# A change to a kernel

A Trainium2 kernel in raw Bass. Each change is traced through the code before it is run; then its result is given, and at the end why.

## The inputs

From the reference program:

~~~python
D_MODEL = 1024
BATCH = 1
SEQ = 256
DEPTH = 2
N_MIXERS = 2
D_PLE = 256
D_FF = 2816
RMS_EPS = 1e-6
SSD_EXPAND = 2
SSD_D_INNER = SSD_EXPAND * D_MODEL
SSD_HEAD_DIM = 64
SSD_HEADS = SSD_D_INNER // SSD_HEAD_DIM
SSD_GROUPS = 8
SSD_D_STATE = 128
SSD_CONV = 5
SSD_CHUNK = 128
SSD_BC = SSD_GROUPS * SSD_D_STATE
SSD_CONV_DIM = SSD_D_INNER + 4 * SSD_BC
SSD_IN_DIM = SSD_D_INNER + SSD_CONV_DIM + 2 * SSD_HEADS
GRID_W = 64
NA_HEAD_DIM = 64
NA_HEADS = D_MODEL // NA_HEAD_DIM
NA_WIN_ROWS = 8
NA_WIN_COLS = 16
NA_QBLOCK_COLS = 16
NA_KBLOCK_COLS = NA_QBLOCK_COLS + NA_WIN_COLS
NA_RPB_ROWS = 2 * NA_WIN_ROWS - 1
NA_RPB_COLS = 2 * NA_WIN_COLS - 1
N_SSD_LAYERS = (DEPTH + 1) // 2
N_NA_LAYERS = DEPTH // 2
DEPTH_2 = 1
HEAD_DIM = 64
N_HEADS_SB = 8
N_HEADS_FOX = 8
N_HEADS_MOBA = 8
BRANCH_WIDTH = 8 * HEAD_DIM
N_BRANCH = 3
D_FF_2 = 4 * D_MODEL
Q_BLOCK = 128
MOBA_BLOCK = 256
MOBA_TOPK = 3
MOBA_Q_CHUNK = 32
NEG_INF = -1e30
FORGET_BIAS_INIT = 2.0
def setup_inputs(seed=0):
    out = dict(first_inputs(seed))
    for name, value in second_inputs(seed + 1).items():
        if name != "x":
            out[name + "_2"] = value
    return out
def setup_inputs(seed=0):
    import zlib
    import numpy as np
    out = dict(_drawn_inputs(seed))
    spreads = {}
    factors = {'ffn1_norm': 4.668,
     'ffn2_norm': 7.13,
     'ple_norm': 27.648,
     'ple_post_norm': 21.557,
     'ssd_d': 7.285,
     'ssd_norm': 4.05,
     'na_q_norm': 24.889,
     'na_k_norm': 28.426,
     'na_rpb': 64.0,
     'norm_mix_2': 7.272,
     'norm_mlp_2': 17.704,
     'norm_final_2': 7.432,
     'b_forget_2': 2.8}
    for name, (base, spread) in spreads.items():
        noise = np.random.default_rng([zlib.crc32(name.encode()), seed]).standard_normal(out[name].shape)
        drawn = base * np.exp(spread * noise) if base else spread * noise
        out[name] = __import__('jax').numpy.asarray(drawn.astype(out[name].dtype))
    for name, factor in factors.items():
        out[name] = (out[name] * factor).astype(out[name].dtype)
    return out
~~~

## The kernel

This version passes the check below. Parts that the changes do not touch are left out, as marked.

~~~python
from contextlib import ExitStack
import numpy as np
import concourse.bass as bass
from concourse import mybir
F32 = mybir.dt.float32
F32R = mybir.dt.float32r
ALU = mybir.AluOpType
ACT = mybir.ActivationFunctionType
AX = mybir.AxisListType.X
P = 128
D = 1024
EPS = 1e-6
BIG = 1e30
NRAW, NSPL = 4, 3
TILE = 2048
C_ID, C_U, C_LO, C_SU, C_SL, C_NLO = (128 * i for i in range(6))
C_REL = 768
C_CM = C_REL + 384
C_NA = C_CM + 128
C_ONE = C_NA + 64
C_NEG = C_ONE + 1
C_HALF = C_NEG + 1
NCST = C_HALF + 2
NORMS = ["ffn1_norm", "mix_norm", "ffn2_norm", "ple_norm"]
PR_N = 0
PR_MIX2, PR_MLP2 = 64, 72
PR_SSD = 80
PR_CW = 96
PR_CB = PR_CW + 240
PR_QN = PR_CB + 48
PR_KN = PR_QN + 1
NPRM = PR_KN + 1
# ... lines 33 to 53 left out
class Queue:
    def __init__(self, name):
        self.name, self.items, self.count = name, [], 0
    def __call__(self, fn, *waits, inc=True):
        self.items.append((fn, [w for w in waits if w is not None], inc))
        if inc:
            self.count += 1
        return (self.name, self.count)
    def emit(self, eng, sems):
        met = {}
        for fn, waits, inc in self.items:
            for name, value in waits:
                if met.get(name, 0) < value:
                    eng.wait_ge(sems[name], value)
                    met[name] = value
            done = fn()
            if inc:
                done.then_inc(sems[self.name], 1)
def program(nc, dr, mem, banks, order):
    T, V, A, G = Queue("T"), Queue("V"), Queue("A"), Queue("G")
    S, AD = Queue("S"), A
    sems_used = {}
    found = []
    def mm(out, lhsT, rhs, *w, start, stop, inc=False, skip=False):
        return T(lambda: nc.tensor.matmul(out, lhsT, rhs, start=start, stop=stop, skip_group_check=skip), *w, inc=inc)
    def tr(out, in_, *w, inc=False):
        return T(lambda: nc.tensor.transpose(out, in_, ident), *w, inc=inc)
    def act(out, in_, func, *w, **kw):
        return A(lambda: nc.scalar.activation(out, in_, func, **kw), *w)
    def tt(q, out, a, b, op, *w):
        e = nc.vector if q is V else nc.gpsimd
        return q(lambda: e.tensor_tensor(out, a, b, op), *w)
    def ts(q, out, a, s1, s2, op0, op1, *w):
        e = nc.vector if q is V else nc.gpsimd
        if op1 is None:
            return q(lambda: e.tensor_scalar(out, a, s1, None, op0), *w)
        return q(lambda: e.tensor_scalar(out, a, s1, s2, op0, op1), *w)
    def stt(out, a, s, b, op0, op1, *w):
        return V(lambda: nc.vector.scalar_tensor_tensor(out, a, s, b, op0, op1), *w)
    def f(x):
        return x.bitcast(F32)
    def dma(q, name, out, in_, *w):
        e = nc.sync if q is S else nc.scalar if q is A else nc.gpsimd
        sems_used[name] = sems_used.get(name, 0) + 16
        q(lambda: e.dma_start(out, in_).then_inc(dr["sems"][name], 16), *w, inc=False)
        return (name, sems_used[name])
    cst, prm, hwb = mem["cst"], mem["prm"], mem["hwb"]
# ... lines 101 to 106 left out
    half = cst[:, C_HALF:C_HALF + 2]
    U, LO = cst[:, C_U:C_U + P], cst[:, C_LO:C_LO + P]
    SU, SL, NLO = cst[:, C_SU:C_SU + P], cst[:, C_SL:C_SL + P], cst[:, C_NLO:C_NLO + P]
    bf = [[] for _ in range(8)]
    class Rot:
        def __init__(self, *ids):
            self.ids, self.i = ids, 0
        def get(self):
            b = self.ids[self.i % len(self.ids)]
            self.i += 1
            return b
    xsrc = dr["x"].rearrange("a (t p) d -> p (a t) d", p=P)
    xin = [dma(S, ("d_x", "d_x1")[t], h[:, t, :], xsrc[:, t, :]) for t in range(2)]
    cin = dma(A, "d_c", cst[:, :], dr["cst"])
# ... lines 121 to 126 left out
    class Stream:
        def __init__(self):
            self.taken = self.split_n = self.dma_n = 0
            self.landed, self.hi_t, self.lo_t, self.rel = {}, {}, {}, {}
            self.pool_lo = False
        def load(self, n):
            if order is None or n >= len(order):
                return
            pieces, a, b = order[n]
            slot = mem["raw"][:, n % NRAW, 0:a * b].rearrange("p (a b) -> p a b", a=a)
            w = [self.hi_t[n - NRAW], self.lo_t[n - NRAW]] if n >= NRAW else []
            c = 0
            for src in pieces:
                wd = src.shape[2]
                tok = dma(S, f"d_w{n % NRAW}", slot[:, :, c:c + wd], src, *w)
                c += wd
            self.landed[n] = tok
        def split(self, n):
            pieces, a, b = order[n]
            raw = mem["raw"][:, n % NRAW, 0:a * b]
            hi, lo = mem["whi"][:, n % NSPL, 0:a * b], mem["wlo"][:, n % NSPL, 0:a * b]
            free = self.rel.get(n - NSPL)
            self.hi_t[n] = act(hi, raw, ACT.Identity, self.landed[n], free)
            self.lo_t[n] = tt(G if self.pool_lo else V, lo, raw, f(hi), ALU.subtract, self.hi_t[n], free)
            self.load(n + NRAW)
        def take(self, pieces, a, b, hold=False):
            n = self.taken
            self.taken += 1
            if order is None:
                found.append((pieces, a, b))
                n = 0
                v = lambda m: mem[m][:, 0, 0:a * b].rearrange("p (a b) -> p a b", a=a)
                return n, v("whi"), v("wlo"), []
            self.ahead(n + NSPL - hold)
            v = lambda m: mem[m][:, n % NSPL, 0:a * b].rearrange("p (a b) -> p a b", a=a)
            return n, v("whi"), v("wlo"), [self.hi_t[n], self.lo_t[n]]
        def ahead(self, n):
            while order is not None and self.split_n < min(n, len(order)):
                self.split(self.split_n)
                self.split_n += 1
        def done(self, n, tok):
            self.rel[n] = tok
    W = Stream()
    def wsrc(w, k0, nk, c0, nc_):
        return w[k0 * P:(k0 + nk) * P, c0:c0 + nc_].rearrange("(k p) c -> p k c", p=P)
    def featmajor(out, hi, lo, j, rhi, rlo, nk, *w):
        for k in range(nk):
            wk = list(w) if k == 0 else []
            mm(out, hi[:, k, j:j + P], rhi[:, k, :], *wk, start=k == 0, stop=False)
            mm(out, hi[:, k, j:j + P], rlo[:, k, :], start=False, stop=False)
            last = mm(out, lo[:, k, j:j + P], rhi[:, k, :], start=False, stop=k == nk - 1, inc=k == nk - 1)
        return last
    def featmajor_first(outs, hi, lo, rhi, rlo, nk, xw, *w):
# ... lines 180 to 186 left out
        toks = []
# ... lines 188 to 191 left out
        return toks
    def tokmajor(outs, hi, lo, xhi, xlo, k0, nk, first, final, *w, xw=None, ends=None):
        last = None
        if ends is not None:
            for t in range(2):
                a = 0
                for c, o in enumerate(outs[t]):
                    z = a + o.shape[1]
                    for k in range(nk):
                        xh, xl = xhi[:, k0 + k, t * P:(t + 1) * P], xlo[:, k0 + k, t * P:(t + 1) * P]
                        wk = list(w) if t + c + k == 0 else []
                        e = k == nk - 1
                        mm(o, xh, hi[:, k, a:z], *wk, xw[k][0] if xw else None, start=first and k == 0, stop=False)
                        mm(o, xh, lo[:, k, a:z], start=False, stop=False)
                        last = mm(o, xl, hi[:, k, a:z], xw[k][1] if xw else None, start=False, stop=final and e, inc=e)
                    ends[t].append(last)
                    a = z
            return last
        order_kt = [(k, t) for k in range(nk) for t in range(2)]
        for i, (k, t) in enumerate(order_kt):
            xh, xl = xhi[:, k0 + k, t * P:(t + 1) * P], xlo[:, k0 + k, t * P:(t + 1) * P]
            nco = len(outs[t])
            wid = [o.shape[1] for o in outs[t]]
            off = [sum(wid[:i]) for i in range(nco)]
            wk = list(w) if i == 0 else []
            wl = []
            if xw is not None:
                wk.append(xw[k][0])
                wl.append(xw[k][1])
            s0 = first and k == 0
            s1 = final and k == nk - 1
            for c in range(nco):
                mm(outs[t][c], xh, hi[:, k, off[c]:off[c] + wid[c]], *(wk if c == 0 else []), start=s0, stop=False)
            for c in range(nco):
                mm(outs[t][c], xh, lo[:, k, off[c]:off[c] + wid[c]], start=False, stop=False)
            for c in range(nco):
                e = k == nk - 1 and t == 1 and c == nco - 1
                last = mm(outs[t][c], xl, hi[:, k, off[c]:off[c] + wid[c]], *wl, start=False, stop=s1, inc=e)
        return last
    ss, ms, rs = st[:, 0:4], st[:, 4:6], st[:, 6:8]
    xn = mem["xn"]
    xnfree = [None]
    def rstd(h_tok):
        out = []
        for t in range(2):
            for c in range(2):
                k = slice(c * 512, (c + 1) * 512)
                a = act(xn[:, t, k], h[:, t, k], ACT.Square, h_tok[t][c], xnfree[0], scale=1.0 / 32, accum_out=ss[:, 2 * t + c:2 * t + c + 1])
            b = ts(V, ms[:, t:t + 1], ss[:, 2 * t:2 * t + 1], ss[:, 2 * t + 1:2 * t + 2], EPS, ALU.add, ALU.add, a)
            out.append(tt(G, rs[:, t:t + 1], ms[:, t:t + 1], half[:, t:t + 1], ALU.pow, b, cin))
        return out
    def parts(b, hi, lo, k0, gcol, *w):
        bank = banks[b]
        src = [bank[:, j * 256:j * 256 + 256] for j in range(2)]
        g = [prm[:, gcol + j:gcol + j + 1] for j in range(2)]
        for j in range(2):
            e1 = act(hi[:, k0 + j, :], src[j], ACT.Identity, *w, scale=g[j])
        toks = []
        for j in range(2):
            e2 = stt(lo[:, k0 + j, :], src[j], g[j], f(hi[:, k0 + j, :]), ALU.mult, ALU.subtract, e1)
            toks.append([e1, e2])
        bf[b] = [e2]
        return toks
    def norm_T(h_tok, gcol, hT_free, bs=(4, 5, 6, 7), ahead=0):
        r = rstd(h_tok)
        last = {}
        for t in range(2):
            x = [ts(V, xn[:, t, c * 512:(c + 1) * 512], h[:, t, c * 512:(c + 1) * 512], rs[:, t:t + 1], None, ALU.mult, None, r[t])
                 for c in range(2)]
            for i, b in enumerate(bs):
                for j in range(2):
                    k = 2 * i + j
                    last[b] = tr(banks[b][:, j * 256 + t * P:j * 256 + t * P + P], xn[:, t, k * P:(k + 1) * P],
                                 x[k // 4], cin, *(bf[b] if t + j == 0 else []), inc=t + j == 2)
        W.ahead(ahead)
        toks = []
        for i, b in enumerate(bs):
            toks += parts(b, hThi, hTlo, 2 * i, gcol + 2 * i, last[b], pin, hT_free)
        xnfree[0] = last[bs[3]]
        return toks
    ftmp, fa = mem["ftmp"], mem["fa"]
    acc = [[banks[4 + 2 * t + c] for c in range(2)] for t in range(2)]
    accb = [[4 + 2 * t + c for c in range(2)] for t in range(2)]
    hT_free = [None]
    aT_free = {}
    fa_free, ft_free = {}, {}
    nchunk = [0]
    def residual(ends, scalar, h_tok, base=4, *w):
        out = [[], []]
        for t in range(2):
            for c in range(2):
                o, k = banks[base + 2 * t + c], slice(c * 512, (c + 1) * 512)
                e = stt(h[:, t, k], o, scalar[t] if isinstance(scalar, list) else scalar, h[:, t, k], ALU.mult, ALU.add,
                        ends[t][c], h_tok[t][c], *w)
                bf[base + 2 * t + c] = [e]
                out[t].append(e)
        return out
    def ffn(h_tok, gcol, w_up, w_down, chunks, gated, after=None, ahead=0):
        xw = norm_T(h_tok, gcol, hT_free[0], (0, 1, 2, 3) if after else (4, 5, 6, 7), ahead)
        aft = after() if after else None
        rot = Rot(0, 1, 2, 3)
        act_tok = {}
        nf = w_down.shape[0]
        for c in range(chunks + 1):
            if c < chunks:
                slot = nchunk[0] % 3
                nchunk[0] += 1
                pe = {}
                bs = [rot.get(), rot.get()]
                for half_ in range(2):
                    col = half_ * nf + c * 256 if gated else (c * 2 + half_) * 256
                    n, hi, lo, w = W.take([wsrc(w_up, 0, 8, col, 256)], 8, 256)
                    outs = []
                    for j in range(2):
                        b, q = (bs[j], half_) if gated else (bs[half_], j)
                        outs.append((b, banks[b][:, q * 256:q * 256 + 256], bf[b] if q == 0 else []))
                    if c + half_ == 0:
                        pe[0, 0], pe[0, 1] = featmajor_first(outs, hi, lo, hThi, hTlo, 8, xw, *w)
                    else:
                        for j, (b, o, bw) in enumerate(outs):
                            pe[half_, j] = featmajor(o, hi, lo, j * P, hThi, hTlo, 8, *w, *bw)
                    W.done(n, pe[half_, 1])
                    hT_free[0] = pe[half_, 1]
                act_tok[c] = []
                if gated:
                    for j in range(2):
                        b, i = bs[j], j
                        e0 = act(ftmp[:, i, :], banks[b][:, 0:256], ACT.Silu, pe[1, j], ft_free.get(i))
                        e1 = tt(V, fa[:, i, 0:256], banks[b][:, 256:512], ftmp[:, i, :], ALU.mult, e0, pe[1, j], fa_free.get(i))
                        ft_free[i] = e1
# ... lines 322 to 338 left out
            if c >= 1:
                p = c - 1
                wid = 1 if gated else 2
                for q in range(wid):
# ... lines 343 to 349 left out
                    fw = sum((bf[b] for bb in accb for b in bb), []) if p == 0 and q == 0 else []
                    ends = [[], []] if fin_ else None
                    last = tokmajor(acc, hi, lo, xh, xl, 0, 2, p == 0 and q == 0, fin_, *w, *fw, xw=act_tok[p][2 * q:2 * q + 2], ends=ends)
                    W.done(n, last)
                aT_free[sl if gated else ("m", p % 2)] = aT_free["last"] = last
        return residual(ends, 0.5 if gated else 1.0, h_tok), aft
    def ple_first(i, free, row_free, base):
        pT, pThi, pTlo, pp, row = (mem[x] for x in (f"pT{i}", f"pThi{i}", f"pTlo{i}", "pp", "row"))
        ld = dma(S, "d_pt", pT[:, :, :], dr["pT"][i], *free)
        lr = dma(S, "d_row", row[:, :], dr["ple_post_norm"][i:i + 1, :].partition_broadcast(P), row_free)
        e1 = act(pThi[:, :, :], pT[:, :, :], ACT.Identity, ld, *free)
        e2 = tt(V, pTlo[:, :, :], pT[:, :, :], f(pThi[:, :, :]), ALU.subtract, e1, *free)
        n, hi, lo, w = W.take([wsrc(dr["ple_w_proj"][i], 0, 2, 0, D)], 2, D)
        outs = [[banks[base + 2 * t + c] for c in range(2)] for t in range(2)]
        fw = sum((bf[base + x] for x in range(4)), [])
        last = tokmajor(outs, hi, lo, pThi, pTlo, 0, 2, True, True, *w, *fw, e1, e2)
        W.done(n, last)
        def after():
            sp, mp, rp = st[:, 8:12], st[:, 12:14], st[:, 14:16]
            for t in range(2):
                for c in range(2):
                    o = pp[:, t, c * 512:(c + 1) * 512]
                    a = act(o, outs[t][c], ACT.Square, last, scale=1.0 / 32, accum_out=sp[:, 2 * t + c:2 * t + c + 1])
                    b = tt(V, o, outs[t][c], row[:, c * 512:(c + 1) * 512], ALU.mult, a, lr)
                    bf[base + 2 * t + c] = [b]
                m = ts(V, mp[:, t:t + 1], sp[:, 2 * t:2 * t + 1], sp[:, 2 * t + 1:2 * t + 2], EPS, ALU.add, ALU.add, a)
                r = tt(G, rp[:, t:t + 1], mp[:, t:t + 1], half[:, t:t + 1], ALU.pow, m)
            return b, r
        return after
    def ple_second(i, h_tok, first):
        pp, sg, rp = mem["pp"], mem["sg"], st[:, 14:16]
        xw = norm_T(h_tok, PR_N + 8 * (4 * i + 3), hT_free[0], (0, 1, 2, 3))
        outs = [[banks[4 + 2 * t + c] for c in range(2)] for t in range(2)]
        out = [[], []]
        for c in range(2):
            for k in range(2):
                n, hi, lo, w = W.take([wsrc(dr["ple_w_gate"][i], 4 * k, 4, c * 512, 512)], 4, 512, c + k == 2)
                fw = bf[4 + c] + bf[6 + c] if k == 0 else []
                ends = [[], []] if k else None
                last = tokmajor([[outs[t][c]] for t in range(2)], hi, lo, hThi, hTlo, 4 * k, 4, k == 0, k == 1, *w, *fw,
                                xw=xw[4 * k:4 * k + 4] if c == 0 else None, ends=ends)
                W.done(n, last)
                hT_free[0] = last
            for t in range(2):
                o = sg[:, t, c * 512:(c + 1) * 512]
                e0 = act(o, outs[t][c], ACT.Sigmoid, ends[t][0])
                bf[4 + 2 * t + c] = [e0]
                e1 = stt(o, o, rp[:, t:t + 1], pp[:, t, c * 512:(c + 1) * 512], ALU.mult, ALU.mult, e0, *first)
                e2 = tt(V, h[:, t, c * 512:(c + 1) * 512], h[:, t, c * 512:(c + 1) * 512], o, ALU.add, e1)
                out[t].append(e2)
        return out
    def ssd(h_tok):
        m = mem
        xs, gate, yThi, yTlo = m["xs"], m["gate"], m["yThi"], m["yTlo"]
        w_in, w_out = dr["ssd_w_in"][0], dr["ssd_w_out"][0]
        dtb, alog, dsk = rows[:, 0:64], rows[:, 64:128], rows[:, 128:160]
        dt, dta, cumk, dtmp = (m["dts"][:, i, :, :] for i in range(4))
        dkd, eoff, dtd, aexp = (m["dts2"][:, i, :] for i in range(4))
        xw = norm_T(h_tok, PR_N + 8 * 1, hT_free[0])
        rot = Rot(0, 1, 2, 3)
        gtok = {}
# ... lines 411 to 423 left out
        n, hi, lo, w = W.take([wsrc(w_in, 0, 8, 8192, 64)], 8, 64)
# ... lines 425 to 427 left out
        for t in range(2):
            e = tt(V, dta[:, t, :], banks[b2[t]][:, 0:64], dtb, ALU.add, last, rin)
            bf[b2[t]] = [e]
        e = act(dtmp, dta, ACT.Abs, e)
# ... lines 432 to 445 left out
        e1 = act(dkd, o[:, 128:192], ACT.Exp, ecum)
        e2 = act(eoff[:, 0:32], o[:, 32:64], ACT.Exp, pe)
# ... lines 448 to 480 left out
        def x_rows(g, es):
            b, sl = trot.get(), [(2 * g) % 4, (2 * g + 1) % 4]
            for j in range(2):
                for t in range(2):
                    pe = tr(banks[b][:, t * 256 + j * P:t * 256 + j * P + P], cv[:, sl[j], t * P:(t + 1) * P],
                            es[j], *(bf[b] if j + t == 0 else []), inc=j + t == 2)
            cv_free[sl[0]] = cv_free[sl[1]] = pe
            e = act(xs[:, g, :, :].rearrange("p t c -> p (t c)"), banks[b][:, :], ACT.Identity, pe)
            bf[b] = [e]
            xtok[g] = e
        late, convd = [], []
        def x_silu():
            if convd:
                g, sl, ev = convd.pop()
                late.append((g, [act(cv[:, sl[j], :], cv[:, sl[j], :], ACT.Silu, ev[j]) for j in range(2)]))
# ... lines 496 to 521 left out
            def after():
                ev = conv(b, [16 + 16 * d + g, 24 + 16 * d + g], [2 * d, 2 * d + 1], pe, True)
                for j in range(2):
                    i = 2 * d + j
                    e1 = act(th[:, i, :], cv[:, i, :], ACT.Tanh, ev[j], th_free.get(i))
                    e2 = stt(bc[:, g % 2, i, :], th[:, i, :], 1.0, cv[:, i, :], ALU.add, ALU.mult, e1, free.get(("bc", g % 2)))
                    cv_free[i] = th_free[i] = e2
                    bctok[g, d] = e2
            return after
        def scaled_x(g):
            hs = lambda x: x.rearrange("p t (h c) -> p t h c", h=4)
            for d in range(2):
                dv = dt[:, :, 32 * d + 4 * g:32 * d + 4 * g + 4].unsqueeze(3).to_broadcast([P, 2, 4, 64])
                tt(G, hs(xd[:, g % 2, d, :, :]), hs(xs[:, g, :, :]), dv, ALU.mult, xtok[g], edt, free.get(("xd", g % 2)))
                dv2 = dtd[:, 32 * d + 4 * g:32 * d + 4 * g + 4].unsqueeze(2).to_broadcast([P, 4, 64])
                e = tt(G, xdd[:, g % 2, d, :].rearrange("p (h c) -> p h c", h=4),
                       xs[:, g, d, :].rearrange("p (h c) -> p h c", h=4), dv2, ALU.mult, edtd, free.get(("xd", g % 2)))
                xdtok[g] = e
            dv = dsk[:, 4 * g:4 * g + 4].unsqueeze(1).unsqueeze(3).to_broadcast([P, 2, 4, 64])
            sktok[g] = tt(G, hs(yt[:, g % 2, :, :]), hs(xs[:, g, :, :]), dv, ALU.mult, rin, free.get(("yt", g % 2)), ygtok[g - 2][1] if g >= 2 else None)
# ... lines 542 to 556 left out
        def products(g):
            B = [bc[:, g % 2, 0, :], bc[:, g % 2, 2, :]]
            C = [bc[:, g % 2, 1, :], bc[:, g % 2, 3, :]]
# ... lines 560 to 604 left out
        def columns_of(g):
            b = rot3.get() if g < 7 else 5
            for j in range(2):
                for t in range(2):
                    pe = tr(banks[b][:, j * 256 + t * P:j * 256 + t * P + P], yt[:, g % 2, t, j * P:(j + 1) * P],
                            ygtok[g][0], *(bf[b] if j + t == 0 else []), inc=j + t == 2)
            free["yt", g % 2] = pe
            for t in range(2):
                e2 = act(sqj[:, g % 2, t, :], yt[:, g % 2, t, :], ACT.Square, ygtok[g][0], ygtok[g - 2][1] if g > 1 else None, accum_out=ssy[:, 2 * g + t:2 * g + t + 1])
            ygtok[g].append(e2)
            ytok[g] = parts(b, yThi, yTlo, 2 * g, PR_SSD + 2 * g, pe, xdtok[g], sktok[g])
# ... lines 616 to 648 left out
        e2 = ygtok[7][1]
# ... lines 650 to 654 left out
    def natt(h_tok, tb_tok):
        m = mem
        qn, v, qT, kT, tb, bm, sr, pt, sq = m["qn"], m["nv"], m["qT"], m["kT"], m["tb"], m["bm"], m["sr"], m["pt"], m["sq"]
# ... lines 658 to 723 left out
        def bias(hd):
            for t in range(2):
                base = tb[:, hd, :]
                ap = list(base.ap)
                win = bass.AP(base.tensor, base.offset + 249 - (3 - 2 * t) * 31, [list(ap[0]), [-31, 4], [-1, 64]])
                bmt[hd] = tt(G, bm[:, hd % 3, t, :].rearrange("p (r c) -> p r c", r=4), win, nam, ALU.add, *tb_tok, cin,
                             free.get(("bm", hd % 3)))
# ... lines 731 to 753 left out
        def stage2(hd):
            i, b = hd % 3, rot.get()
            for kt in range(2):
                for t in range(2):
                    pe = tr(banks[b][:, kt * 256 + t * P:kt * 256 + t * P + P], sr[:, i, t * 256 + kt * P:t * 256 + kt * P + P],
                            state[hd], *(bf[b] if kt + t == 0 else []), inc=kt + t == 2)
            free["sr", i] = pe
            e = act(pt[:, hd % 2, :], banks[b][:, :], ACT.Identity, pe, free.get(("pt", hd % 2)))
            bf[b] = [e]
            state[hd] = e
        def stage3(hd):
            p0 = 64 * (hd % 2)
            if hd % 2 == 0:
                state["o"] = rot.get()
            b = state["o"]
            for kt in range(2):
                pe = mm(banks[b][p0:p0 + 64, 0:256], v[:, kt, hd * 64:hd * 64 + 64], pt[:, hd % 2, kt * 256:kt * 256 + 256],
                        state[hd], vt, *(bf[b] if kt == 0 and hd % 2 == 0 else []), start=kt == 0, stop=kt == 1, inc=kt == 1)
            free["pt", hd % 2] = pe
            if hd % 2:
                k = hd // 2
                e1 = act(oThi[:, k, :], banks[b][:, 0:256], ACT.Identity, pe, hT_free[0])
                e2 = tt(V, oTlo[:, k, :], banks[b][:, 0:256], f(oThi[:, k, :]), ALU.subtract, e1)
                bf[b] = [e1, e2]
                otok[k] = [e1, e2]
# ... lines 779 to 781 left out
        for i in range(18):
            if i < 16:
                if i + 2 < 16:
                    bias(i + 2)
                stage1(i)
            if 1 <= i < 17:
                stage2(i - 1)
            if i >= 2:
                stage3(i - 2)
        out = [[], []]
        for c in range(2):
            bs = [2 * t + c for t in range(2)]
            for k in range(2):
                n, hi, lo, w = W.take([wsrc(w_out, 4 * k, 4, c * 512, 512)], 4, 512, c + k == 2)
                fw = bf[bs[0]] + bf[bs[1]] if k == 0 else []
                ends = [[], []] if k else None
                last = tokmajor([[banks[b]] for b in bs], hi, lo, oThi, oTlo, 4 * k, 4, k == 0, k == 1, *w, *fw,
                                xw=[otok[4 * k + x] for x in range(4)], ends=ends)
                W.done(n, last)
                hT_free[0] = last
            if c:
                first = ple_first(1, [free["q"], free["pt", 0], free["pt", 1]], None, 4)
            for t in range(2):
                e = tt(V, h[:, t, c * 512:(c + 1) * 512], banks[bs[t]], h[:, t, c * 512:(c + 1) * 512], ALU.add, ends[t][0], h_tok[t][c])
                bf[bs[t]] = [e]
                out[t].append(e)
        return out, first
    def three(h_tok):
        m = mem
        qk, v3, gts, s1, s2, ck = m["qk"], m["v3"], m["gts"], m["s1"], m["s2"], m["ckm"]
        lsg, cq, lt = m["lsg"], m["cq"], m["lt"]
        oT = m["oT"]
        w_in = dr["w_in_2"][0]
        xw = norm_T(h_tok, PR_MIX2, hT_free[0])
        rot = Rot(0, 1, 2, 3)
        qktok, vtok = {}, {}
        def qk_tile(col, which, half_):
# ... lines 819 to 826 left out
            W.done(n, pe)
            e = act(qk[:, which, 2 * half_:2 * half_ + 2, :].rearrange("p a b -> p (a b)"), banks[b][:, :], ACT.Identity, pe,
                    scale=0.125 if which % 2 == 0 else 1.0)
            bf[b] = [e]
            qktok[which, 2 * half_] = qktok[which, 2 * half_ + 1] = e
        def v_tiles(col, br):
            b2 = [rot.get(), rot.get()]
            for k in range(2):
                n, hi, lo, w = W.take([wsrc(w_in, 4 * k, 4, col, 512)], 4, 512)
                fw = bf[b2[0]] + bf[b2[1]] if k == 0 else []
                last = tokmajor([[banks[b][:, :]] for b in b2], hi, lo, hThi, hTlo, 4 * k, 4, k == 0, k == 1, *w, *fw)
                W.done(n, last)
            for t in range(2):
                e = act(v3[:, br, t, :], banks[b2[t]][:, :], ACT.Identity, last)
                bf[b2[t]] = [e]
            vtok[br] = e
# ... lines 843 to 848 left out
        n, hi, lo, w = W.take([wsrc(w_in, 0, 8, 3072, 8)], 8, 8)
# ... lines 850 to 868 left out
        def gate_tile(i):
            n, hi, lo, w = W.take([wsrc(w_in, 0, 8, 4616 + i * 256, 256)], 8, 256)
            b = grot.get()
            for j in range(2):
                pe = featmajor(banks[b][:, j * 256:j * 256 + 256], hi, lo, j * P, hThi, hTlo, 8, *w, *(bf[b] if j == 0 else []))
            W.done(n, pe)
            hT_free[0] = pe
            e = act(gts[:, 2 * i:2 * i + 2, :].rearrange("p a b -> p (a b)"), banks[b][:, :], ACT.Identity, pe)
            bf[b] = [e]
            gtok[i] = e
# ... lines 879 to 883 left out
        def two(x):
            ap = list(x.ap)
            return bass.AP(x.tensor, x.offset, [list(ap[0]), [256, 2], [1, P]])
        def qkap(which, hd, lo_, hi_):
            p0 = 64 * (hd % 2)
            return qk[p0:p0 + 64, which, hd // 2, lo_:hi_]
        def scores(br, hd, b):
            w = bf[b] + [qktok[2 * br, hd // 2], qktok[2 * br + 1, hd // 2]]
            q, k = 2 * br, 2 * br + 1
            if br == 0:
                mm(banks[b][:, 0:256], qkap(k, hd, 0, P), qkap(q, hd, 0, 256), *w, start=True, stop=True)
                return mm(banks[b][:, 256:384], qkap(k, hd, P, 256), qkap(q, hd, P, 256), start=False, stop=True, inc=True, skip=True)
            mm(banks[b][:, 0:P], qkap(q, hd, 0, P), qkap(k, hd, 0, P), *w, start=True, stop=True)
            return mm(banks[b][:, P:384], qkap(q, hd, P, 256), qkap(k, hd, 0, 256), start=True, stop=True, inc=True)
# ... lines 898 to 940 left out
        def stage2(n):
            br, i, j = n // 8, n % 3, n % 2
            s, o = s1[:, i, :], s2[:, j, :]
            b, e = state[n]
            if br == 0:
                mm(banks[b][:, 0:256], NLO, s[:, 0:256], e, start=False, stop=False, skip=True)
                mm(banks[b][:, P:256], neg.to_broadcast([P, P]), s[:, 256:384], start=False, stop=False, skip=True)
                pe = mm(banks[b][:, 256:384], NLO, s[:, 256:384], start=False, stop=True, inc=True, skip=True)
                free["s1", i] = pe
                e = ts(V, o, banks[b][:, 0:384], 0.0, None, ALU.min, None, pe, free.get(("s2", j)))
                bf[b] = [e]
                e = act(o, o, ACT.Exp, e)
                e = tt(V, two(o), two(o), SU.unsqueeze(1).to_broadcast([P, 2, P]), ALU.mult, e)
                state[n] = e
                return
            b = arot.get()
            tr(banks[b][:, 0:P], s[:, 0:P], e, *bf[b])
            tr(banks[b][:, P:256], s[:, P:256])
            pe = tr(banks[b][:, 256:384], s[:, 256:384], inc=True)
            free["s1", i] = pe
            e = act(o, banks[b][:, 0:384], ACT.Identity, pe, free.get(("s2", j)))
            bf[b] = [e]
            state[n] = e
        otok = {}
        def stage3(n):
            br, hd, j = n // 8, n % 8, n % 2
            p0 = 64 * (hd % 2)
            if hd % 2 == 0:
                state["o"] = arot.get()
            b = state["o"]
            mm(banks[b][p0:p0 + 64, 0:256], v3[:, br, 0, hd * 64:hd * 64 + 64], s2[:, j, 0:256], state[n], vtok[br],
               *(bf[b] if hd % 2 == 0 else []), start=True, stop=False, skip=True)
            pe = mm(banks[b][p0:p0 + 64, P:256], v3[:, br, 1, hd * 64:hd * 64 + 64], s2[:, j, 256:384], start=False, stop=True, inc=True, skip=True)
            free["s2", j] = pe
            if hd % 2:
                e = act(oT[:, br * 4 + hd // 2, :], banks[b][:, 0:256], ACT.Identity, pe)
                bf[b] = [e]
                otok[br] = e
# ... lines 979 to 994 left out
        for br in range(3):
# ... lines 996 to 999 left out
            lo4 = hTlo[:, sl:sl + 4, :].rearrange("p a b -> p (a b)")
            e1 = act(hi4, o4, ACT.Identity, otok[br], hT_free[0], rel.get(br - 2))
            e2 = tt(V, lo4, o4, f(hi4), ALU.subtract, e1)
            for c in range(2):
                n, hi, lo, w = W.take([wsrc(dr["w_branch_2"][0, br], 0, 4, c * 512, 512)], 4, 512)
                for q in range(4):
# ... lines 1006 to 1010 left out
                    if q % 2:
                        bk = slice(blk - 1, blk + 1)
                        fl = lambda x: x.rearrange("p a b -> p (a b)")
                        gsl = fl(gts[:, br * 8 + blk - 1:br * 8 + blk + 1, :])
# ... lines 1015 to 1019 left out
                        else:
                            e = tt(V, gsl, banks[b][:, :], gsl, ALU.mult, pe, *gw)
                            bf[b] = [e]
                            e = tt(V, fl(mix[:, bk, :]), fl(mix[:, bk, :]), gsl, ALU.add, e, mtok[blk])
                        mtok[blk - 1] = mtok[blk] = e
                        if br == 2:
                            a1 = act(fl(mixhi[:, bk, :]), fl(mix[:, bk, :]), ACT.Identity, e)
                            a2 = tt(V, fl(mixlo[:, bk, :]), fl(mix[:, bk, :]), f(fl(mixhi[:, bk, :])), ALU.subtract, a1)
                            mtok[blk - 1, "s"] = mtok[blk, "s"] = [a1, a2]
                W.done(n, pe)
            rel[br] = pe
        hT_free[0] = pe
        out = [[], []]
        for c in range(2):
            bs = [4 + 2 * t + c for t in range(2)]
            for k in range(2):
                n, hi, lo, w = W.take([wsrc(dr["w_out_2"][0], 4 * k, 4, c * 512, 512)], 4, 512, c + k == 2)
                fw = bf[bs[0]] + bf[bs[1]] if k == 0 else []
                ends = [[], []] if k else None
                last = tokmajor([[banks[b]] for b in bs], hi, lo, mixhi, mixlo, 4 * k, 4, k == 0, k == 1, *w, *fw,
                                xw=[mtok[4 * k + x, "s"] for x in range(4)], ends=ends)
                W.done(n, last)
            for t in range(2):
                e = tt(V, h[:, t, c * 512:(c + 1) * 512], banks[bs[t]], h[:, t, c * 512:(c + 1) * 512], ALU.add, ends[t][0], h_tok[t][c])
                bf[bs[t]] = [e]
                out[t].append(e)
        return out, last
    for n in range(NRAW):
        W.load(n)
    h_tok = [[x, x] for x in xin]
    tb_tok = []
    rp = dr["rpb"]
    for i in range(2):
        base = PR_N + 32 * i
        h_tok, _ = ffn(h_tok, base, dr["ffn1_w_gu"][i], dr["ffn1_w_down"][i], 11, True, ahead=1 - i)
        if i == 0:
            h_tok, first = ssd(h_tok)
        else:
            h_tok, first = natt(h_tok, tb_tok)
        h_tok, first = ffn(h_tok, base + 16, dr["ffn2_w_gu"][i], dr["ffn2_w_down"][i], 11, True, first)
        if i == 0:
            for half_ in range(2):
                src = bass.AP(rp.tensor, 464 - 249 - 15 - (4 - half_) * 31, [[1, 64], [465, 16], [1, 250]])
                tb_tok = [dma(S, "d_tb", mem["tb"][64 * half_:64 * half_ + 64, :, 0:250], src, aT_free["last"])]
        h_tok = ple_second(i, h_tok, first)
    h_tok, last = three(h_tok)
    lr = dma(A, "d_row", mem["row"][:, :], dr["norm_final_2"].rearrange("(a d) -> a d", a=1).partition_broadcast(P), last)
    h_tok, _ = ffn(h_tok, PR_MLP2, dr["w_up_2"][0], dr["w_down_2"][0], 8, False)
    r = rstd(h_tok)
    outd = dr["out"].rearrange("a (t p) d -> p (a t) d", p=P)
    for t in range(2):
        e = stt(xn[:, t, :], h[:, t, :], rs[:, t:t + 1], mem["row"][:, :], ALU.mult, ALU.mult, r[t], lr)
        fin = dma(S, "d_out", outd[:, t, :], xn[:, t, :], e)
    S(lambda: nc.sync.nop(), fin, inc=False)
    return dict(T=T, V=V, A=A, G=G, S=S), found
def layout(nc):
    at = [16512]
    mem = {}
    def put(name, shape, dt=F32, offset=None):
        size = int(np.prod(shape[1:])) * 4
        o = at[0] if offset is None else offset
        mem[name] = nc.alloc_sbuf_tensor_at(name, list(shape), dt, offset=o)
        if offset is None:
            at[0] += (size + 63) // 64 * 64
        return o + (size + 63) // 64 * 64
    put("cst", [P, NCST])
    put("prm", [P, NPRM])
    put("hwb", [P, 288])
    put("rows", [P, 168])
    put("row", [P, D])
    put("st", [P, 256])
    put("h", [P, 2, D])
    put("hThi", [P, 8, 256], F32R)
    put("hTlo", [P, 8, 256], F32R)
    a0 = at[0]
    put("aThi", [P, 3, 2, 256], F32R)
    put("aTlo", [P, 3, 2, 256], F32R)
    put("oT", [P, 12, 256], F32, a0)
    put("raw", [P, NRAW, TILE])
    put("whi", [P, NSPL, TILE], F32R)
    put("wlo", [P, NSPL, TILE], F32R)
    z = at[0]
    def phase(*items):
        o = z
        for name, shape, *dt in items:
            o = put(name, shape, dt[0] if dt else F32, o)
        if o > 229368:
            raise ValueError(f"{items[-1][0]} ends at {o}")
        return o
    phase(("ftmp", [P, 2, 256]), ("fa", [P, 2, 512]), ("pp", [P, 2, D]), ("xn", [P, 2, D]))
    for i, o in enumerate((z + 33 * 1024, z + 0)):
        put(f"pT{i}", [P, 2, 256], F32, o)
        put(f"pThi{i}", [P, 2, 256], F32R, o + 2048)
        put(f"pTlo{i}", [P, 2, 256], F32R, o + 4096)
    put("sg", [P, 2, D], F32, z + 48 * 1024 + 64)
    put("a4hi", [P, 2, 4, 256], F32R, z + 40960)
    put("a4lo", [P, 2, 4, 256], F32R, z + 40960 + 8192)
    end = phase(("xs", [P, 8, 2, 256]), ("gate", [P, 8, 2, 256]), ("bc", [P, 2, 4, 256]), ("xd", [P, 2, 2, 2, 256]), ("xdd", [P, 2, 2, 256]),
          ("E", [P, 4, 512]), ("Wt", [P, 2, 2, 512]), ("cv", [P, 4, 256]), ("th", [P, 4, 256]))
    o = a0
    for name, shape in (("cbm", [P, 4, P]), ("cbo", [P, 256]), ("yt", [P, 2, 2, 256]), ("yt2", [P, 2, 256]), ("dts", [P, 4, 2, 64]), ("dts2", [P, 4, 64])):
        o = put(name, shape, F32, o)
    put("dhi", [P, 2, 64], F32R, end)
    put("dlo", [P, 2, 64], F32R, end + 512)
    put("tri", [P, 2, P], F32R, end + 1024)
    put("yThi", [P, 16, 256], F32R, z)
    put("yTlo", [P, 16, 256], F32R, z + 16384)
    phase(("qn", [P, 4, 512]), ("nv", [P, 2, D]), ("qT", [P, 8, 256]), ("kT", [P, 8, 256]), ("tb", [P, 16, 256]), ("bm", [P, 3, 2, 256]),
          ("sr", [P, 3, 512]), ("pt", [P, 2, 512]), ("sq", [P, 2, 512]))
    phase(("qk", [P, 6, 4, 256]), ("v3", [P, 3, 2, 512]), ("gts", [P, 24, 256]), ("s1", [P, 3, 384]), ("s2", [P, 2, 384]), ("ckm", [P, 2, 384]),
          ("lsg", [P, 2, 8]), ("cq", [P, 2, 8]), ("lt", [P, 2, 8]))
    phase(("mixhi", [P, 8, 256], F32R), ("mixlo", [P, 8, 256], F32R), ("mix", [P, 8, 256]))
    return mem
def build(nc, dr):
    mem = layout(nc)
    with ExitStack() as ctx:
        banks = [ctx.enter_context(nc.psum_tensor(f"bank{i}", [P, 512], F32))[:, :] for i in range(8)]
        names = ["T", "V", "A", "G", "S", "d_x", "d_x1", "d_c", "d_p", "d_r", "d_pt", "d_row", "d_tb", "d_out"] + [f"d_w{i}" for i in range(NRAW)]
        sems = {n: ctx.enter_context(nc.semaphore("s_" + n)) for n in names}
        dr = dict(dr, sems=sems)
        _, order = program(nc, dr, mem, banks, None)
        q, _ = program(nc, dr, mem, banks, order)
        block = ctx.enter_context(nc.Block())
        @block.sync
        def _(e):
            q["S"].emit(e, sems)
        @block.scalar
        def _(e):
            q["A"].emit(e, sems)
        @block.vector
        def _(e):
            q["V"].emit(e, sems)
        @block.gpsimd
        def _(e):
            q["G"].emit(e, sems)
        @block.tensor
        def _(e):
            q["T"].emit(e, sems)
WHOLE = ["x", "ffn1_w_gu", "ffn1_w_down", "ffn2_w_gu", "ffn2_w_down", "ple_w_gate", "ple_w_proj", "ple_post_norm", "ssd_w_in",
         "ssd_dt_bias", "ssd_a_log", "ssd_d", "ssd_w_out", "na_w_qkv", "na_w_out", "w_in_2", "b_forget_2", "w_branch_2",
         "w_out_2", "w_up_2", "w_down_2", "norm_final_2"]
def columns(a):
    return np.asarray(a).reshape(-1, P).T
def kernel(**inputs):
# ... lines 1164 to 1167 left out
    prm = [columns(a[n][i]) for i in range(2) for n in NORMS]
# ... lines 1169 to 1178 left out
    for name, v in arrays.items():
        ins["in_" + name] = v
        dr[name] = nc.dram_tensor("in_" + name, v.shape, F32, kind="ExternalInput").ap()
    dr["out"] = nc.dram_tensor("out_0", (1, 256, D), F32, kind="ExternalOutput").ap()
# ... lines 1183 to 1186 left out
~~~

## The check

Each version is built for the chip and then run in the instruction-level simulator with its race detector on. The run must end, and the outputs must be finite and agree with the reference within bounds. A version can fail by a data race, a semaphore race, a deadlock, NaN or inf, wrong values, a read of memory that it has not written, or a refusal by the build. The simulator fills memory that was never written with NaN and refuses most reads of bytes that still belong to an earlier tile. The race detector takes semaphore waits and drains, with what follows from them, as order. Queue order serves between TensorE's matmuls and transposes, except in the row-tile case below; on another engine it does not order a compute instruction's write after an earlier compute instruction's read, whatever the distance. It also counts as data races, when nothing orders them, two engines on one PSUM bank and 32-partition quadrant, reads included; two matmuls from different row tiles of one tiling mode into one bank and quadrant; and two Pool instructions in which different Q7 cores both read or both write the same 16 partitions, the cores being counted from each operand's start partition. A wait on an engine's compute instruction covers its earlier compute instructions. Most reads of SBUF or PSUM bytes last written under another tensor's name are refused, padding included.

## Change 1, to the kernel above

~~~diff
--- before.py
+++ after.py
@@ -231,32 +231,40 @@
     ss, ms, rs = st[:, 0:4], st[:, 4:6], st[:, 6:8]
     xn = mem["xn"]
     xnfree = [None]
-    def rstd(h_tok):
-        out = []
-        for t in range(2):
-            for c in range(2):
-                k = slice(c * 512, (c + 1) * 512)
-                a = act(xn[:, t, k], h[:, t, k], ACT.Square, h_tok[t][c], xnfree[0], scale=1.0 / 32, accum_out=ss[:, 2 * t + c:2 * t + c + 1])
-            b = ts(V, ms[:, t:t + 1], ss[:, 2 * t:2 * t + 1], ss[:, 2 * t + 1:2 * t + 2], EPS, ALU.add, ALU.add, a)
-            out.append(tt(G, rs[:, t:t + 1], ms[:, t:t + 1], half[:, t:t + 1], ALU.pow, b, cin))
-        return out
+    class Residual:
+        def __init__(self):
+            self.tok, self.sq = [[None] * 2 for _ in range(2)], [None] * 2
+        def put(self, t, c, tok):
+            self.tok[t][c] = tok
+            k = slice(c * 512, (c + 1) * 512)
+            self.sq[t] = act(xn[:, t, k], h[:, t, k], ACT.Square, tok, xnfree[0], scale=1.0 / 32, accum_out=ss[:, 2 * t + c:2 * t + c + 1])
+            if t == 0 and c == 1:
+                self.rstd(0)
+        def rstd(self, t):
+            if t == 0 and self.sq[0] is None:
+                return self.r0
+            b = ts(V, ms[:, t:t + 1], ss[:, 2 * t:2 * t + 1], ss[:, 2 * t + 1:2 * t + 2], EPS, ALU.add, ALU.add, self.sq[t])
+            r = tt(G, rs[:, t:t + 1], ms[:, t:t + 1], half[:, t:t + 1], ALU.pow, b, cin)
+            if t == 0:
+                self.r0, self.sq[0] = r, None
+            return r
     def parts(b, hi, lo, k0, gcol, *w):
         bank = banks[b]
         src = [bank[:, j * 256:j * 256 + 256] for j in range(2)]
-        g = [prm[:, gcol + j:gcol + j + 1] for j in range(2)]
+        g, e1 = [prm[:, gcol + j:gcol + j + 1] for j in range(2)], []
         for j in range(2):
-            e1 = act(hi[:, k0 + j, :], src[j], ACT.Identity, *w, scale=g[j])
+            e1.append(act(hi[:, k0 + j, :], src[j], ACT.Identity, *w, scale=g[j]))
         toks = []
         for j in range(2):
-            e2 = stt(lo[:, k0 + j, :], src[j], g[j], f(hi[:, k0 + j, :]), ALU.mult, ALU.subtract, e1)
-            toks.append([e1, e2])
+            e2 = stt(lo[:, k0 + j, :], src[j], g[j], f(hi[:, k0 + j, :]), ALU.mult, ALU.subtract, e1[1])
+            toks.append([e1[j], e2])
         bf[b] = [e2]
         return toks
     def norm_T(h_tok, gcol, hT_free, bs=(4, 5, 6, 7), ahead=0):
-        r = rstd(h_tok)
         last = {}
         for t in range(2):
-            x = [ts(V, xn[:, t, c * 512:(c + 1) * 512], h[:, t, c * 512:(c + 1) * 512], rs[:, t:t + 1], None, ALU.mult, None, r[t])
+            r = h_tok.rstd(t)
+            x = [ts(V, xn[:, t, c * 512:(c + 1) * 512], h[:, t, c * 512:(c + 1) * 512], rs[:, t:t + 1], None, ALU.mult, None, r)
                  for c in range(2)]
             for i, b in enumerate(bs):
                 for j in range(2):
@@ -277,14 +285,14 @@
     fa_free, ft_free = {}, {}
     nchunk = [0]
     def residual(ends, scalar, h_tok, base=4, *w):
-        out = [[], []]
+        out = Residual()
         for t in range(2):
             for c in range(2):
                 o, k = banks[base + 2 * t + c], slice(c * 512, (c + 1) * 512)
                 e = stt(h[:, t, k], o, scalar[t] if isinstance(scalar, list) else scalar, h[:, t, k], ALU.mult, ALU.add,
-                        ends[t][c], h_tok[t][c], *w)
+                        ends[t][c], h_tok.tok[t][c], *w)
                 bf[base + 2 * t + c] = [e]
-                out[t].append(e)
+                out.put(t, c, e)
         return out
     def ffn(h_tok, gcol, w_up, w_down, chunks, gated, after=None, ahead=0):
         xw = norm_T(h_tok, gcol, hT_free[0], (0, 1, 2, 3) if after else (4, 5, 6, 7), ahead)
@@ -380,7 +388,7 @@
         pp, sg, rp = mem["pp"], mem["sg"], st[:, 14:16]
         xw = norm_T(h_tok, PR_N + 8 * (4 * i + 3), hT_free[0], (0, 1, 2, 3))
         outs = [[banks[4 + 2 * t + c] for c in range(2)] for t in range(2)]
-        out = [[], []]
+        out = Residual()
         for c in range(2):
             for k in range(2):
                 n, hi, lo, w = W.take([wsrc(dr["ple_w_gate"][i], 4 * k, 4, c * 512, 512)], 4, 512, c + k == 2)
@@ -396,7 +404,7 @@
                 bf[4 + 2 * t + c] = [e0]
                 e1 = stt(o, o, rp[:, t:t + 1], pp[:, t, c * 512:(c + 1) * 512], ALU.mult, ALU.mult, e0, *first)
                 e2 = tt(V, h[:, t, c * 512:(c + 1) * 512], h[:, t, c * 512:(c + 1) * 512], o, ALU.add, e1)
-                out[t].append(e2)
+                out.put(t, c, e2)
         return out
     def ssd(h_tok):
         m = mem
@@ -788,7 +796,7 @@
                 stage2(i - 1)
             if i >= 2:
                 stage3(i - 2)
-        out = [[], []]
+        out = Residual()
         for c in range(2):
             bs = [2 * t + c for t in range(2)]
             for k in range(2):
@@ -802,9 +810,9 @@
             if c:
                 first = ple_first(1, [free["q"], free["pt", 0], free["pt", 1]], None, 4)
             for t in range(2):
-                e = tt(V, h[:, t, c * 512:(c + 1) * 512], banks[bs[t]], h[:, t, c * 512:(c + 1) * 512], ALU.add, ends[t][0], h_tok[t][c])
+                e = tt(V, h[:, t, c * 512:(c + 1) * 512], banks[bs[t]], h[:, t, c * 512:(c + 1) * 512], ALU.add, ends[t][0], h_tok.tok[t][c])
                 bf[bs[t]] = [e]
-                out[t].append(e)
+                out.put(t, c, e)
         return out, first
     def three(h_tok):
         m = mem
@@ -1029,7 +1037,7 @@
                 W.done(n, pe)
             rel[br] = pe
         hT_free[0] = pe
-        out = [[], []]
+        out = Residual()
         for c in range(2):
             bs = [4 + 2 * t + c for t in range(2)]
             for k in range(2):
@@ -1040,13 +1048,16 @@
                                 xw=[mtok[4 * k + x, "s"] for x in range(4)], ends=ends)
                 W.done(n, last)
             for t in range(2):
-                e = tt(V, h[:, t, c * 512:(c + 1) * 512], banks[bs[t]], h[:, t, c * 512:(c + 1) * 512], ALU.add, ends[t][0], h_tok[t][c])
+                e = tt(V, h[:, t, c * 512:(c + 1) * 512], banks[bs[t]], h[:, t, c * 512:(c + 1) * 512], ALU.add, ends[t][0], h_tok.tok[t][c])
                 bf[bs[t]] = [e]
-                out[t].append(e)
+                out.put(t, c, e)
         return out, last
     for n in range(NRAW):
         W.load(n)
-    h_tok = [[x, x] for x in xin]
+    h_tok = Residual()
+    for t in range(2):
+        for c in range(2):
+            h_tok.put(t, c, xin[t])
     tb_tok = []
     rp = dr["rpb"]
     for i in range(2):
@@ -1065,7 +1076,7 @@
     h_tok, last = three(h_tok)
     lr = dma(A, "d_row", mem["row"][:, :], dr["norm_final_2"].rearrange("(a d) -> a d", a=1).partition_broadcast(P), last)
     h_tok, _ = ffn(h_tok, PR_MLP2, dr["w_up_2"][0], dr["w_down_2"][0], 8, False)
-    r = rstd(h_tok)
+    r = [h_tok.rstd(t) for t in range(2)]
     outd = dr["out"].rearrange("a (t p) d -> p (a t) d", p=P)
     for t in range(2):
         e = stt(xn[:, t, :], h[:, t, :], rs[:, t:t + 1], mem["row"][:, :], ALU.mult, ALU.mult, r[t], lr)
@@ -1103,11 +1114,13 @@
         o = z
         for name, shape, *dt in items:
             o = put(name, shape, dt[0] if dt else F32, o)
+        print(items[-1][0], z, o)
         if o > 229368:
             raise ValueError(f"{items[-1][0]} ends at {o}")
         return o
-    phase(("ftmp", [P, 2, 256]), ("fa", [P, 2, 512]), ("pp", [P, 2, D]), ("xn", [P, 2, D]))
-    for i, o in enumerate((z + 33 * 1024, z + 0)):
+    phase(("ftmp", [P, 2, 256]), ("fa", [P, 2, 512]), ("pp", [P, 2, D]))
+    put("xn", [P, 2, D], F32, z + 32 * 1024)
+    for i, o in enumerate((z + 40 * 1024, z + 0)):
         put(f"pT{i}", [P, 2, 256], F32, o)
         put(f"pThi{i}", [P, 2, 256], F32R, o + 2048)
         put(f"pTlo{i}", [P, 2, 256], F32R, o + 4096)
@@ -1124,8 +1137,8 @@
     put("tri", [P, 2, P], F32R, end + 1024)
     put("yThi", [P, 16, 256], F32R, z)
     put("yTlo", [P, 16, 256], F32R, z + 16384)
-    phase(("qn", [P, 4, 512]), ("nv", [P, 2, D]), ("qT", [P, 8, 256]), ("kT", [P, 8, 256]), ("tb", [P, 16, 256]), ("bm", [P, 3, 2, 256]),
-          ("sr", [P, 3, 512]), ("pt", [P, 2, 512]), ("sq", [P, 2, 512]))
+    phase(("qn", [P, 4, 512]), ("sq", [P, 2, 512]), ("gap", [P, 512]), ("tb", [P, 16, 256]), ("nv", [P, 2, D]), ("qT", [P, 8, 256]),
+          ("kT", [P, 8, 256]), ("bm", [P, 3, 2, 256]), ("sr", [P, 3, 512]), ("pt", [P, 2, 512]))
     phase(("qk", [P, 6, 4, 256]), ("v3", [P, 3, 2, 512]), ("gts", [P, 24, 256]), ("s1", [P, 3, 384]), ("s2", [P, 2, 384]), ("ckm", [P, 2, 384]),
           ("lsg", [P, 2, 8]), ("cq", [P, 2, 8]), ("lt", [P, 2, 8]))
     phase(("mixhi", [P, 8, 256], F32R), ("mixlo", [P, 8, 256], F32R), ("mix", [P, 8, 256]))
~~~

### Trace

1. The diff, hunk by hunk.
 - `rstd` becomes class `Residual`: `put` stores a token and issues the Square into `xn`, `ss` at once. `put(0, 1)` also issues the t=0 statistics (`ms`, `rs`). `norm_T` calls `h_tok.rstd(t)`.
 - `parts`: `e1` becomes a list, and `toks` carries `e1[j]`.
 - `residual`, `ple_second`, `natt`, `three` and the start build a `Residual`. The end calls `rstd` per t.
 - Layout: a `print`. `xn` moves to z+32768. `pT0` and its parts move to z+40960. The natt phase is reordered, with a new `gap`.

2. Is each statistic computed once, and from valid sums? In `residual`, the order is put(0,0), put(0,1), put(1,0), put(1,1). In `ple_second`, `natt` and `three` it is (0,0), (1,0), (0,1), (1,1). In both, `self.sq[0]` at put(0,1) is the c=1 Square, later on A than the c=0 Square, so one wait covers both `ss` columns. `self.r0, self.sq[0] = r, None` makes the later `rstd(0)` return `r0`. `rstd(1)` runs once, after both t=1 puts. At the start, `put` waits on `xin[t]`, and `half` is guarded by `cin` on the pow. Values are unchanged.

3. Are the small columns reused safely? A Square overwriting `ss` waits on `tok`, a V instruction issued after the earlier V read of `ss`. `ms` is rewritten on V after V has waited for `r`, through the `x` instructions, so G's read is over. `rs` is rewritten by G after waiting for `b`, which follows V's reads by `x`; a wait on an instruction covers its earlier ones. The last residual's statistics follow the same chain.

4. Does the earlier Square race on `h`? It reads `h[:, t, k]` after `tok`, its V writer. The next V write of these bytes comes after V has executed `b`, which waits for `self.sq[t]`. All four Squares are therefore finished before any later residual write. Closed by the operand `self.sq[t]`.

5. Does the Square race on `xn` itself? `xnfree[0] = last[bs[3]]` is the final transpose of the last `norm_T`; the TensorE semaphore at that value covers the other banks' transposes, which had waited on V's writes. `put` passes `xnfree[0]`. V's overwrite at t waits for `r`, which waits for that t's Squares. The first puts have no predecessor.

6. Can the additions deadlock? Every token is created when an earlier item is queued, and each queue is emitted in that same order. The new V instruction in put(0,1) waits for an A instruction that waits for the V instruction before it. The program order is itself a feasible execution, weight DMAs included, because `load` waits only for existing `hi_t` and `lo_t`. No cycle.

7. `parts`: may T start on `hi` j=0 before j=1 is written? With `[e1[0], e2]` it may, and it reads only that half there. `e2` of each j waits for `e1[1]`, so V reads the bank after both A reads; A and V do not meet in a bank. Release remains `bf[b] = [e2]`, after the last V read. In the printed `tokmajor`, each k waits for its own `xw[k][0]` and `xw[k][1]`. `featmajor_first` is partly left out; its printed argument is the whole `xw`.

8. Offsets in the base phase: `ftmp` 0–2048, `fa` 2048–6144, `pp` 6144–14336. `xn` is 32768–40960, `pT0` group 40960–47104, `sg` 49216–57408, `a4` 40960–57344. `xn` touches none of these.

9. `xn` against the ssd phase: `xs` 0–16384, `gate` 16384–32768, `bc` 32768–40960, `xd` 40960–49152. So `xn` is exactly `bc`. On entry, `bc` is written by V after `conv`, fed by a later T product, hence after the transposes that read `xn`. On exit, the Squares wait for a V residual that waits for the output projection on T, behind T's reads of `bc`, in order. V's own writes to `bc` lie earlier on V. Closed for the printed accesses.

10. `xn` against natt: `qn` 0–8192, `sq` –12288, `gap` –14336, `tb` –30720, `nv` –38912, `qT` –47104, `kT` –55296, `bm` –61440, `sr` –67584, `pt` –71680. `xn` covers parts of `nv` and `qT`. Their reads by T precede the output projection, and the first put follows its `ends[t][0]`. New writes to `nv` and `qT` follow projections on T, after the norm transposes. The phase grows by 2048 bytes yet stays below ssd's 77824, so space holds.

11. Does `tb` survive? It is loaded after ffn2 of layer 0 and read by G in `bias`. Between these, `ple_second` writes `pp` (ends 14336), `xn` (from 32768) and `sg`; ffn1 writes up to 6144. Bytes 14336–30720 stay untouched. Its DMA waits for `aT_free["last"]`, long after ssd's y projection on T, which consumed `yThi`/`yTlo`. Both DMAs count on `d_tb`, and the token is the full 32.

12. Other moved natt tensors. `sq` at 8192–12288 replaces `pp`, last read by V in `ple_second(0)`; a whole ffn separates them, with V results passing to T. `pp` is rewritten in `after()` behind `last`, a T instruction that waited for V's `pTlo`. Early `bm` writes at 55296 overlap the tail of `sg`; G has already waited for V's later rstd inputs, so `sg` is done. `pT1` at 0–6144 still meets only `qn`.

13. `xn` against three: `qk` 0–24576, `v3` –36864, `gts` –61440. `v3` is read by T and `gts` by V before the residual V instruction that the Square waits for. On entry, A writes both behind T products that follow the transposes. Closed.

14. `pT0` at 40960–47104 now overlays `xd` instead of `bc`. `ple_first` guards the DMA, A and V writes with `*free`. The call for i=0 is in left-out lines and the diff does not alter it. T reads `xd` in `outputs`, also left out. Whether the tokens in `free` follow the last `xd` read cannot be read off. Should they cover only `bc`'s release, a race on `xd` would be possible. No printed line shows that failure.

15. `print` only writes to the console and `gap` is never accessed. Operands and engines of the moved instructions are unchanged.

16. Forecast: no fault follows from the printed lines. The riskiest printed access is the early Square into `xn`, closed by its `tok` and `xnfree[0]` waits. The residual doubt is `pT0` over `xd`, which would appear as a data race.

Verdict before the run: it passes the check (chance of passing: 73 in 100).

### Result

The version passed the check.

## Why change 1 passed

A near version failed with a data race:

~~~text
RaceCondition: Single-core race (core 0)
WRITE(xn_67) without proper synchronization with prior op READ(mixlo_116) which is PE instruction #10182, but this WRITE is only synchronized with PE instructions through #10173.
Prior Instruction I-17156 :  PE Matmult out=[dt.float32@bank6_set:[[512, 128], [1, 512]]] in=[dt.float32r@whi_62_set+1024:[[6144, 128], [1, 512]], dt.float32r@mixlo_116_set+1664:[[2048, 128], [1, 128]]] start_tensor_calc=False stop_tensor_calc=False tile_size=(128, 128) tile_position=(0, 0) 
[cut]
~~~

From that version to this one:

~~~diff
--- before.py
+++ after.py
@@ -1115,9 +1115,11 @@
         for name, shape, *dt in items:
             o = put(name, shape, dt[0] if dt else F32, o)
+        print(items[-1][0], z, o)
         if o > 229368:
             raise ValueError(f"{items[-1][0]} ends at {o}")
         return o
-    phase(("ftmp", [P, 2, 256]), ("fa", [P, 2, 512]), ("pp", [P, 2, D]), ("xn", [P, 2, D]))
-    for i, o in enumerate((z + 33 * 1024, z + 0)):
+    phase(("ftmp", [P, 2, 256]), ("fa", [P, 2, 512]), ("pp", [P, 2, D]))
+    put("xn", [P, 2, D], F32, z + 32 * 1024)
+    for i, o in enumerate((z + 40 * 1024, z + 0)):
         put(f"pT{i}", [P, 2, 256], F32, o)
         put(f"pThi{i}", [P, 2, 256], F32R, o + 2048)
@@ -1136,6 +1138,6 @@
     put("yThi", [P, 16, 256], F32R, z)
     put("yTlo", [P, 16, 256], F32R, z + 16384)
-    phase(("qn", [P, 4, 512]), ("nv", [P, 2, D]), ("qT", [P, 8, 256]), ("kT", [P, 8, 256]), ("tb", [P, 16, 256]), ("bm", [P, 3, 2, 256]),
-          ("sr", [P, 3, 512]), ("pt", [P, 2, 512]), ("sq", [P, 2, 512]))
+    phase(("qn", [P, 4, 512]), ("sq", [P, 2, 512]), ("gap", [P, 512]), ("tb", [P, 16, 256]), ("nv", [P, 2, D]), ("qT", [P, 8, 256]),
+          ("kT", [P, 8, 256]), ("bm", [P, 3, 2, 256]), ("sr", [P, 3, 512]), ("pt", [P, 2, 512]))
     phase(("qk", [P, 6, 4, 256]), ("v3", [P, 3, 2, 512]), ("gts", [P, 24, 256]), ("s1", [P, 3, 384]), ("s2", [P, 2, 384]), ("ckm", [P, 2, 384]),
           ("lsg", [P, 2, 8]), ("cq", [P, 2, 8]), ("lt", [P, 2, 8]))
~~~

The riskiest new access is the early Square in `put`. In `three`, `put(0, 0)` writes `xn[:, 0, 0:512]` after only a V add that waited for `ends[0][0]`, while TensorE still runs the t=1 matmuls from `mixhi` and `mixlo`.

In the near version `xn` lay at z+14336 to 22528 and `mixlo` at z+8192 to 16384. The first quarter of `xn`, 14336 to 16384, is exactly `mixlo` blocks 6 and 7. The message fits: offset 1664 is 6·256+128, so k=6, t=1, into bank6 (t=1, c=0). Each k has three matmuls and its `xl` one comes last, so k=6 is the ninth after `ends[0][0]`: 10173+9 = 10182. Nothing orders that read before the write.

`put("xn", [P, 2, D], F32, z + 32 * 1024)` removes the overlap, since the mix phase ends at 24576. With the old natt order `tb` would occupy 32768 to 49152 and be overwritten by `xn` after its load; the second hunk puts it at 14336 to 30720.

In the kernel before the change the same overlap existed, but `lr = dma(A, "d_row", ..., last)` made A wait for `last` before the Squares. The deciding rule, that a write on one engine needs a wait covering another engine's earlier read, comes from the message; the Trainium skill's architecture page agrees that engines synchronize only through semaphores.

On a chip. No chip run of this version is shown, and a pass in the simulator leaves that open.

The trace in hindsight. Step 11 is wrong on one point: `ple_second` only reads `pp`; it is `after()`, called in `ffn` before `tb` is loaded, that writes it, so the conclusion on `tb` stands. Steps 8 to 13, which place `xn` and the other moved tensors against the base, ssd, natt and three phases, decided it, and their byte ranges recount correctly. They omit the place that broke the near version: `mixhi` and `mixlo` are still being read by TensorE when `put(0, 0)` runs. Step 13 compares `xn` only with `qk`, `v3` and `gts`. Step 9 likewise does not set `xn` at 32768 against `yTlo`, which ends there. The reasons given therefore close only part of the risk.

Steps 7 and 14 touch left-out lines. The doubt in step 14, `pT0` over `xd`, is settled for the simulator: no race was reported. The pass does not show which token in `free` orders it.

To carry over. When a scratch write is issued earlier, before the last read of a finished phase, compare its bytes with every operand the still-running matmuls read, and look for a wait on the same queue, such as one on a DMA, that used to stand before it.
